# A change to a kernel

A Trainium2 kernel in raw Bass. Each change is traced through the code before it is run; then its result is given, and at the end why.

## The inputs

From the reference program:

~~~python
D_MODEL = 1024
BATCH = 1
SEQ = 512
DEPTH = 1
D_MIX = D_MODEL
A_HEADS = 8
A_HEAD_DIM = 64
A_WIDTH = A_HEADS * A_HEAD_DIM
IDX_HEADS = 8
IDX_DIM = 32
TOPK_MAX = 256
B_HEADS = 8
B_NOPE_DIM = 64
B_ROPE_DIM = 32
B_V_DIM = 64
B_WIDTH = B_HEADS * B_V_DIM
Q_LORA = 256
KV_LORA = 128
ROPE_THETA = 10000.0
Q_BLOCK = 128
DEEPNORM_ALPHA = (2 * DEPTH) ** 0.25
DEEPNORM_BETA = (8 * DEPTH) ** -0.25
LN_EPS = 1e-5
RMS_EPS = 1e-6
IN_SPLITS = (A_WIDTH, A_WIDTH, A_WIDTH, A_WIDTH, IDX_HEADS * IDX_DIM, IDX_DIM, IDX_HEADS,
             Q_LORA, KV_LORA, B_ROPE_DIM, B_WIDTH)
D_IN = sum(IN_SPLITS)
kernel_name = "hymba_dsa_mla_deepnorm_layer"
_drawn_inputs = setup_inputs
def setup_inputs(seed: int = 0) -> dict:
    key = jax.random.key(seed)
    ks = jax.random.split(key, 10)
    x = jax.random.normal(ks[0], (BATCH, SEQ, D_MODEL), jnp.float32)
    positions = jnp.broadcast_to(jnp.arange(SEQ, dtype=jnp.int32), (BATCH, SEQ))
    col_scale = jnp.concatenate([
        jnp.ones((2 * A_WIDTH,), jnp.float32),
        jnp.full((A_WIDTH,), DEEPNORM_BETA, jnp.float32),
        jnp.ones((D_IN - 3 * A_WIDTH,), jnp.float32)])
    w_in = jax.random.normal(ks[1], (DEPTH, D_MODEL, D_IN), jnp.float32) * (D_MODEL ** -0.5) * col_scale
    q_norm_g = 1.0 + 0.01 * jax.random.normal(ks[2], (DEPTH, Q_LORA), jnp.float32)
    w_uq = jax.random.normal(ks[3], (DEPTH, Q_LORA, B_HEADS * (B_NOPE_DIM + B_ROPE_DIM)), jnp.float32) * (Q_LORA ** -0.5)
    kv_norm_g = 1.0 + 0.01 * jax.random.normal(ks[4], (DEPTH, KV_LORA), jnp.float32)
    ukv_scale = jnp.concatenate([jnp.ones((B_NOPE_DIM,), jnp.float32),
                                 jnp.full((B_V_DIM,), DEEPNORM_BETA, jnp.float32)])
    w_ukv = (jax.random.normal(ks[5], (DEPTH, KV_LORA, B_HEADS, B_NOPE_DIM + B_V_DIM), jnp.float32)
             * (KV_LORA ** -0.5) * ukv_scale).reshape(DEPTH, KV_LORA, B_HEADS * (B_NOPE_DIM + B_V_DIM))
    w_out = jax.random.normal(ks[6], (DEPTH, D_MIX, D_MODEL), jnp.float32) * (D_MIX ** -0.5) * DEEPNORM_BETA
    ln_g = 1.0 + 0.01 * jax.random.normal(ks[7], (DEPTH, D_MODEL), jnp.float32)
    ln_b = 0.01 * jax.random.normal(ks[8], (DEPTH, D_MODEL), jnp.float32)
    return {"x": x, "positions": positions, "w_in": w_in, "q_norm_g": q_norm_g,
            "w_uq": w_uq, "kv_norm_g": kv_norm_g, "w_ukv": w_ukv, "w_out": w_out,
            "ln_g": ln_g, "ln_b": ln_b}
def setup_inputs(seed=0):
    import zlib
    import numpy as np
    out = dict(_drawn_inputs(seed))
    spreads = {}
    factors = {'q_norm_g': 8.0, 'w_uq': 3.33, 'kv_norm_g': 8.0, 'ln_g': 5.73, 'ln_b': 5.982}
    for name, (base, spread) in spreads.items():
        noise = np.random.default_rng([zlib.crc32(name.encode()), seed]).standard_normal(out[name].shape)
        drawn = base * np.exp(spread * noise) if base else spread * noise
        out[name] = __import__('jax').numpy.asarray(drawn.astype(out[name].dtype))
    for name, factor in factors.items():
        out[name] = (out[name] * factor).astype(out[name].dtype)
    return out
~~~

## The kernel

This version passes the check below. Parts that the changes do not touch are left out, as marked.

~~~python
import numpy as np
import concourse.bass as bass
from concourse import mybir
from contextlib import ExitStack
P = 128
SEQ, D_MODEL = 512, 1024
TT = SEQ // P
KT = D_MODEL // P
A_HEADS, A_DIM = 8, 64
A_WIDTH = A_HEADS * A_DIM
IDX_HEADS, IDX_DIM = 8, 32
TOP_K = min(256, SEQ // 4)
B_HEADS, NOPE, ROPE_D, V_DIM = 8, 64, 32, 64
# ... lines 14 to 18 left out
BANK = 512
FREQ_A, FREQ_B = A_DIM // 2, ROPE_D // 2
# ... lines 21 to 23 left out
def build(nc, x, xT, positions, freqs, w_in, q_norm_g, w_uq, kv_norm_g, w_ukv, w_out, ln_g, ln_b, out):
    f32, f32r, i32 = mybir.dt.float32, mybir.dt.float32r, mybir.dt.int32
    ACT, ALU = mybir.ActivationFunctionType, mybir.AluOpType
    c0 = 4 * A_WIDTH
    N_IDX = IDX_HEADS * IDX_DIM + IDX_DIM + IDX_HEADS
    N_LAT = Q_LORA + KV_LORA + ROPE_D
    GROUPS = [(c0, N_IDX), (c0 + N_IDX, N_LAT), (0, BANK), (A_WIDTH, BANK), (2 * A_WIDTH, BANK),
              (3 * A_WIDTH, BANK), (c0 + N_IDX + N_LAT, BANK)]
    G_IDX, G_LAT, G_Q, G_K, G_V, G_GA, G_GB = range(7)
# ... lines 33 to 37 left out
    LOADS = [(w_in_v[:, 2 * q:2 * q + 2, c:c + n], n) for c, n in GROUPS for q in range(KT // 2)]
    C_UQN = 2 * len(LOADS)
    LOADS.append((w_uq_v[:, :, 0:B_HEADS * NOPE], B_HEADS * NOPE))
    C_UQP = 2 * len(LOADS)
    LOADS.append((w_uq_v[:, :, B_HEADS * NOPE:B_HEADS * B_QK], B_HEADS * ROPE_D))
    C_UKN = 2 * len(LOADS)
    C_UKV = C_UKN + 1
    LOADS.append((w_ukv_v, BANK))
    C_OUT = 2 * len(LOADS)
    LOADS += [(w_out_v[:, k], BANK) for k in range(KT)]
# ... lines 48 to 50 left out
    def width(c):
        return LOADS[c // 2][1]
    ORDER = [3, 2, 1, 0]
    HEADS = A_HEADS
# ... lines 55 to 60 stand in the diff
        return v, m, h, (m + 1) * P
    O_AFTER = [NU_A + HEADS * (i + 1) + OT_AT - T_LAG for i in range(TT - 1)] + [NU]
    slots = []
    for u in range(NU + 1):
        if u < NU:
            slots.append(u)
        for i in range(TT):
            for b in range(2):
                if u == O_AFTER[i] + b * (i < TT - 1):
                    slots.append((i, b))
    OUT_AT = [NU_A + HEADS * (i + 1) + OT_AT + 2 for i in range(TT)]
# ... lines 72 to 77 stand in the diff
    x_hi = sb("x_hi", 0, [P, KT, SEQ], f32r)
    x_lo = sb("x_lo", 16, [P, KT, SEQ], f32r)
    qbT = sb("qbT", 0, [B_QK, B_HEADS, SEQ])
    kaT_swap = sb("kaT_swap", 178, [P, A_HEADS, SEQ], f32r)
    wo_lo_a = sb("wo_lo_a", 178, [P, KT // 2, 2, BANK], f32r)
    w_hi = sb("w_hi", 32, [P, RING, BANK], f32r)
    w_lo = sb("w_lo", 48, [P, RING, BANK], f32r)
    wo_hi = sb("wo_hi", 32, [P, KT, 2, BANK], f32r)
    w_raw = sb("w_raw", 64, [P, RING, BANK])
    qpe_tok = sb("qpe_tok", 76, [P, TT, B_HEADS * ROPE_D])
    x_res = sb("x_res", 64, [P, 2, D_MODEL])
    lng = sb("lng", 72, [P, D_MODEL])
    lnb = sb("lnb", 76, [P, D_MODEL])
    iqT = sb("iqT", 80, [P, IDX_HEADS, SEQ - P], f32r)
    ikT = sb("ikT", 92, [P, SEQ], f32r)
    latT_hi = sb("latT_hi", 80, [P, QL_T + 1, SEQ], f32r)
# ... lines 94 to 99 stand in the diff
    x_raw = sb("x_raw", 98, [P, KT, SEQ])
    iq_st = sb("iq_st", 98, [P, TT - 1, IDX_HEADS, 4, IDX_DIM])
    ik_st = sb("ik_st", 110, [P, TT, 4, IDX_DIM])
    kaT = sb("kaT", 98, [P, A_HEADS, SEQ], f32r)
    wo_lo_b = sb("wo_lo_b", 98, [P, KT // 2, 2, BANK], f32r)
    q_tok = sb("q_tok", 114, [P, TT, A_WIDTH])
    k_tok = sb("k_tok", 122, [P, TT, A_WIDTH])
    kbT = sb("kbT", 114, [B_QK, B_HEADS, SEQ])
    relu = sb("relu", 130, [P, 4, BANK])
    q_tmp = sb("q_tmp", 130, [P, 2, BANK])
    vb = sb("vb", 130, [P, TT, B_HEADS * V_DIM])
    idx_tok = sb("idx_tok", 138, [P, TT, N_IDX])
    lat_tok = sb("lat_tok", 143, [P, TT, N_LAT])
    gate = sb("gate", 138, [P, TT, D_MODEL])
# ... lines 114 to 131 stand in the diff
        return y_last if i == TT - 1 else y
    SCORE_AT = {1: 0, 2: 2 * P, 3: 5 * P}
    at = 0
    def col(n):
# ... lines 136 to 142 left out
    neg_max, row_sum, rinv = col(8), col(NU), col(HEADS)
    stats, aggr, rstd = col(24), col(3), col(1)
    minus_half, unused = col(2 * TT), col(1)
    with ExitStack() as ctx:
        ps = ctx.enter_context(nc.psum_tensor("ps", [P, 8, BANK], f32))
        acc, side = ps[:, 0:4], ps[:, 4:8]
        ps_o, ps_y, ps_s, ps_pT = ps[:, 0:2], ps[:, 2:4], ps[:, 4:6], ps[:, 6:8]
        def sem(name):
            return ctx.enter_context(nc.semaphore(name))
        x_loaded = [sem(f"x_loaded{i}") for i in range(5)]
        w_loaded = [sem(f"w_loaded{i}") for i in range(RPAIR)]
        pos_loaded, norm_g_loaded, ln_loaded = sem("pos_loaded"), sem("norm_g_loaded"), sem("ln_loaded")
        xres_loaded = [sem(f"xres_loaded{i}") for i in range(2)]
        kaT_swapped, kpe_copied, stored = sem("kaT_swapped"), sem("kpe_copied"), sem("stored")
        const_ready = sem("const_ready")
        x_hi_ready, x_lo_ready = sem("x_hi_ready"), sem("x_lo_ready")
        w_hi_ready, w_lo_ready = sem("w_hi_ready"), sem("w_lo_ready")
        warm_ready = sem("warm_ready")
        wo_hi_ready = sem("wo_hi_ready")
        wo_lo_ready = sem("wo_lo_ready")
        chunk_used = sem("chunk_used")
        acc_ready = sem("acc_ready")
        side_ready = sem("side_ready")
        acc_read = [sem(f"acc_read{i}") for i in range(4)]
        side_read = [sem(f"side_read{i}") for i in range(4)]
        trig_arg_ready, trig_ready = sem("trig_arg_ready"), sem("trig_ready")
        idx_split = sem("idx_split")
        relu_used = sem("relu_used")
        lat_ms_ready, lat_rs_ready = sem("lat_ms_ready"), sem("lat_rs_ready")
        lat_normed, lat_hi_ready = sem("lat_normed"), sem("lat_hi_ready")
        kpe_rotated, qpe_rotated = sem("kpe_rotated"), sem("qpe_rotated")
        q_step, q_rotated = sem("q_step"), sem("q_rotated")
        k_rotated = sem("k_rotated")
        a_hi_ready = sem("a_hi_ready")
        bias_ready = sem("bias_ready")
# ... lines 178 to 183 stand in the diff
        var_ready, rstd_ready = sem("var_ready"), sem("rstd_ready")
        dve_step = sem("dve_step")
        block = ctx.enter_context(nc.Block())
        F_IQ, F_IK = 0, 2 * (TT - 1)
        F_LOGIT = F_IK + 1
        F_LAT = F_LOGIT + (TT - 1) * IDX_HEADS
        F_QT = F_LAT + QL_T + 1
# ... lines 191 to 196 left out
        A_END = A_VB + TT
        A_QPET, A_KPET = A_END + 2, A_END + 6
        def seen(n):
            return 2 * (n // 4)
        def last_seen(fills, bank):
            return seen([n for n in fills if n % 4 == bank][-1]) + 2
        ACC_LAST = [last_seen([*range(A_END), A_QPET, A_QPET + 1, A_KPET], b) for b in range(4)]
        SIDE_LAST = [last_seen(range(F_END), b) for b in range(4)]
        def wait_chunk_used(eng, c):
            g, k = divmod(c, KT)
            if k < KT - 1:
                eng.wait_ge(chunk_used, (KT - 1) * g + k + 1)
            else:
                eng.wait_ge(acc_ready, TT * (g + 1))
        def wait_tok(eng, g, m):
            eng.wait_ge(acc_read[m], 2 * (g + 1))
# ... lines 213 to 218 stand in the diff
            else:
                eng.wait_ge(w_hi_ready, C_OUT + j - RING + 1)
        @block.sync
        def _(sp):
            def load(q):
                if q >= RPAIR and 2 * q < C_OUT + RING:
                    sp.wait_ge(w_lo_ready, 2 * (q - RPAIR) + 2)
                elif q >= RPAIR:
                    sp.wait_ge(w_lo_ready, C_OUT + q - RPAIR - C_OUT // 2 + 1)
                    sp.wait_ge(wo_lo_ready, q - RPAIR - C_OUT // 2 + 1)
                src, n = LOADS[q]
                s = 2 * (q % RPAIR)
                sp.dma_start(w_raw[:, s:s + 2, 0:n], src).then_inc(w_loaded[q % RPAIR], 16)
            xT_v = xT.rearrange("(k p) t -> p k t", p=P)
            for q, (a, b) in enumerate(((0, 1), (1, 2), (2, 4), (4, 6), (6, 8))):
# ... lines 234 to 243 left out
            for n in range(F_KT, F_END):
                sp.wait_ge(side_read[n % 4], seen(n) + 2)
                h = 2 * (n - F_KT)
                for a in range(2):
                    sp.dma_start(kaT_swap[A_DIM * a:A_DIM * (a + 1), h:h + 2, :].bitcast(f32),
                                 kaT[A_DIM * (1 - a):A_DIM * (2 - a), h:h + 2, :].bitcast(f32)).then_inc(kaT_swapped, 16)
# ... lines 250 to 252 left out
            sp.wait_ge(acc_read[2], ACC_LAST[2])
            sp.dma_start(kbT[NOPE:B_QK, 1:B_HEADS, :],
                         kbT[NOPE:B_QK, 0:1, :].broadcast_to([ROPE_D, B_HEADS - 1, SEQ])).then_inc(kpe_copied, 16)
# ... lines 256 to 259 left out
            sp.dma_start(lng[:, :], ln_g.broadcast_to([P, D_MODEL])).then_inc(ln_loaded, 16)
            sp.dma_start(lnb[:, :], ln_b.broadcast_to([P, D_MODEL])).then_inc(ln_loaded, 16)
# ... lines 262 to 273 left out
        def _(pool):
# ... lines 275 to 283 left out
            def rotate_queries(m):
# ... lines 285 to 288 left out
                src, t1, t2 = (v.rearrange("p (h a f) -> p h a f", a=2, f=FREQ_A)
# ... lines 290 to 293 left out
                for a in range(2):
                    pool.tensor_tensor(t1[:, :, a], src[:, :, a], cos, ALU.mult).then_inc(q_step, 1)
                    pool.tensor_tensor(t2[:, :, a], src[:, :, 1 - a], sin, ALU.mult).then_inc(q_step, 1)
                pool.wait_ge(q_step, 4 * (m + 1))
                pool.tensor_tensor(src[:, :, 0], t1[:, :, 0], t2[:, :, 0], ALU.subtract).then_inc(q_rotated, 1)
                pool.tensor_tensor(src[:, :, 1], t1[:, :, 1], t2[:, :, 1], ALU.add).then_inc(q_rotated, 1)
            for c in range(C_OUT):
# ... lines 301 to 303 left out
                pool.tensor_tensor(w_lo[:, s, 0:n], w_raw[:, s, 0:n], w_hi[:, s, 0:n], ALU.subtract).then_inc(w_lo_ready, 1)
# ... lines 305 to 308 left out
                if c in Q_ROTATE_AT:
                    rotate_queries(Q_ROTATE_AT.index(c))
            for m in range(TT):
# ... lines 312 to 316 left out
                n = B_HEADS * ROPE_D
                src, t1, t2 = (v.rearrange("p (h a f) -> p h a f", a=2, f=FREQ_B)
                               for v in (qpe_tok[:, m, :], tmp[:, 0, 0:n], tmp[:, 1, 0:n]))
                cos, sin = (trig[:, j, m, FREQ_A:NFREQ].unsqueeze(1).broadcast_to([P, B_HEADS, FREQ_B]) for j in (1, 0))
                for a in range(2):
                    pool.tensor_tensor(t1[:, :, a], src[:, :, a], cos, ALU.mult).then_inc(q_step, 1)
                    pool.tensor_tensor(t2[:, :, a], src[:, :, 1 - a], sin, ALU.mult).then_inc(q_step, 1)
# ... lines 324 to 329 stand in the diff
                wait_wo_hi(pool, c - C_OUT)
                if k == 0:
                    pool.wait_ge(scores_ready, NU_A)
                pool.tensor_tensor(wo_lo(k, 0), w_raw[:, c % RING, :], wo_hi[:, k, 0], ALU.subtract).then_inc(w_lo_ready, 1)
# ... lines 334 to 337 left out
        def _(act):
            act.dma_start(w_raw[:, 0:2, 0:N_IDX], LOADS[0][0]).then_inc(w_loaded[0], 16)
            def split_hi(c):
                n, s = width(c), c % RING
                act.wait_ge(w_loaded[(c // 2) % RPAIR], 16 * (c // 2 // RPAIR + 1))
                if c >= C_OUT:
                    k, half = divmod(c - C_OUT, 2)
                    dst = wo_hi[:, k, half]
                else:
                    dst = w_hi[:, s, 0:n]
                    if c >= RING:
                        wait_chunk_used(act, c - RING)
                act.activation(dst, w_raw[:, s, 0:n], ACT.Copy).then_inc(w_hi_ready, 1)
            def evac_group(g):
                dst = {G_IDX: idx_tok, G_LAT: lat_tok, G_Q: q_tok, G_K: k_tok, G_V: va}.get(g, gate)
                off = A_WIDTH if g == G_GB else 0
                n = GROUPS[g][1]
                if g == G_GA:
# ... lines 356 to 358 left out
                for m in range(TT):
                    act.wait_ge(acc_ready, TT * g + m + 1)
                    act.activation(dst[:, m, off:off + n], acc[:, m, 0:n],
                                   ACT.Silu if g in (G_GA, G_GB) else ACT.Copy).then_inc(acc_read[m], 2)
            for k in range(KT):
                act.wait_ge(x_loaded[k if k < 2 else 1 + k // 2], 16)
                act.activation(x_hi[:, k, :], x_raw[:, k, :], ACT.Copy).then_inc(x_hi_ready, 1)
                split_hi(k)
            def evac_idxT(n):
                act.wait_ge(side_ready, n + 1)
                if n < F_IK:
                    m, quad = divmod(n, 2)
                    dst = iqT[:, 4 * quad:4 * quad + 4, m * P:(m + 1) * P]
                else:
                    dst = ikT[:, :].rearrange("p (a b) -> p a b", a=4)
                act.activation(dst, side[:, n % 4].rearrange("p (a b) -> p a b", a=4), ACT.Copy).then_inc(side_read[n % 4], 2)
            def relu_unit(i):
                n, N = F_LOGIT + i, (2 + i // IDX_HEADS) * P
# ... lines 377 to 379 left out
                act.activation(relu[:, i % 4, 0:N], side[:, n % 4, 0:N], ACT.Relu, scale=IDX_DIM ** -0.5).then_inc(side_read[n % 4], 2)
# ... lines 381 to 387 left out
            def high_parts(first, i):
                dst, n = (qaT if first == F_QT else kaT), first + i
                act.wait_ge(side_ready, n + 1)
                for a in range(2):
                    rows = slice(A_DIM * a, A_DIM * (a + 1))
                    act.activation(dst[rows, 2 * i + a, :], side[rows, n % 4], ACT.Copy).then_inc(a_hi_ready, 1)
# ... lines 394 to 430 left out
            for m in range(TT):
                act.wait_ge(acc_ready, A_QPE + m + 1)
                act.activation(qpe_tok[:, m, :], acc[:, m, 0:B_HEADS * ROPE_D], ACT.Copy).then_inc(acc_read[m], 2)
            act.wait_ge(const_ready, 5)
            act.activation(unused, minus_half[:, 0:1], ACT.Exp)
            def evac_qpeT(j):
                quad, r = divmod(j, 2)
                act.wait_ge(acc_ready, A_END + quad + 1)
                ins = act.activation(qbT[NOPE:B_QK, 4 * quad + r, :], ps_y[32 * r:32 * r + 32, quad], ACT.Copy)
                if r == 1:
                    ins.then_inc(acc_read[2 + quad], 1)
            def exp_unit(u):
                N = unit(u)[3]
                act.wait_ge(masked_ready, u + 1)
                act.activation(probs[:, u % NPROBS, 0:N], probs[:, u % NPROBS, 0:N], ACT.Exp, bias=neg_max[:, u % 8:u % 8 + 1],
                               scale=-1.0, accum_out=row_sum[:, u:u + 1]).then_inc(probs_ready, 1)
            for first, dst in ((A_QN, qbT), (A_KN, kbT)):
                for p in range(4):
                    act.wait_ge(acc_ready, first + p + 1)
                    act.activation(dst[0:NOPE, 2 * p, :], acc[0:NOPE, p], ACT.Copy).then_inc(acc_read[p], 1)
# ... lines 451 to 453 left out
            for m in range(TT):
                act.wait_ge(acc_ready, A_VB + m + 1)
                act.activation(vb[:, m, :], acc[:, m], ACT.Copy).then_inc(acc_read[m], 2)
            def copy_probsT(u):
                N = unit(u)[3]
# ... lines 459 to 478 stand in the diff
                    evac_qpeT(u - PET_AT - 1)
                if u == PET_AT + 7:
                    act.wait_ge(acc_ready, A_END + 3)
# ... lines 482 to 489 stand in the diff
            def step(ins):
                ins.then_inc(dve_step, 1)
                count[0] += 1
                return count[0]
            def after(ins):
                dve.wait_ge(dve_step, step(ins))
            V = nc.vector
            def x_low(k):
                dve.wait_ge(x_loaded[k if k < 2 else 1 + k // 2], 16)
                dve.wait_ge(x_hi_ready, k + 1)
                V.tensor_tensor(x_lo[:, k, :], x_raw[:, k, :], x_hi[:, k, :], ALU.subtract).then_inc(x_lo_ready, 1)
# ... lines 501 to 510 left out
            after(V.tensor_copy(pos_f, pos_i[:, :]))
            for half in range(2):
                dst = ang[:, half * nt:(half + 1) * nt].rearrange("p (t f) -> p t f", t=TT)
                last = step(V.tensor_tensor(dst, pos_f.unsqueeze(2).broadcast_to([P, TT, NFREQ]),
                                            freq_sb[:, :].unsqueeze(1).broadcast_to([P, TT, NFREQ]), ALU.mult))
            dve.wait_ge(dve_step, last)
            for half in range(2):
                s = slice(half * nt, (half + 1) * nt)
                last = step(V.tensor_scalar(turns[:, s], ang[:, s], float(1 / two_pi), 0.25 * half, ALU.mult, ALU.add))
# ... lines 520 to 529 left out
            def rope(dst, src, m, heads, half, f0, wait=None):
# ... lines 531 to 551 left out
            for m in range(TT):
# ... lines 553 to 566 left out
                V.tensor_tensor(kst[:, 2:4].bitcast(f32r), k3, kst[:, 0:2], ALU.subtract).then_inc(idx_split, 1)
            dve.wait_ge(idx_split, TT)
            for m in range(TT):
                wait_tok(dve, G_LAT, m)
                for j, (a, b) in enumerate(((0, Q_LORA), (Q_LORA, Q_LORA + KV_LORA))):
                    src = lat_tok[:, m, a:b]
# ... lines 573 to 581 left out
            for m in range(TT):
                for j, (a, b) in enumerate(((0, Q_LORA), (Q_LORA, Q_LORA + KV_LORA))):
                    last = V.tensor_scalar(lat_tok[:, m, a:b], lat_tok[:, m, a:b], lat_r[:, 2 * m + j:2 * m + j + 1],
                                           None, ALU.mult).then_inc(lat_normed, 1)
# ... lines 586 to 589 left out
            for i in range((TT - 1) * IDX_HEADS):
                m, h = 1 + i // IDX_HEADS, i % IDX_HEADS
                N = (m + 1) * P
# ... lines 593 to 597 left out
                V.scalar_tensor_tensor(out=sc, in0=relu[:, i % 4, 0:N], scalar=iw[:, m * IDX_HEADS + h:m * IDX_HEADS + h + 1],
                                       in1=causal[:, SEQ - N:SEQ] if h == 0 else sc, op0=ALU.mult,
                                       op1=ALU.add).then_inc(relu_used, 1)
# ... lines 601 to 611 left out
            V.tensor_scalar(score[:, :], score[:, :], TAKEN, NEG, ALU.not_equal, ALU.mult).then_inc(bias_ready, 1)
            for t in range(QL_T + 1):
                n = F_LAT + t
                dve.wait_ge(lat_hi_ready, t + 1)
                V.scalar_tensor_tensor(out=latT_lo[:, t, :], in0=side[:, n % 4], scalar=gq[:, t:t + 1] if t < QL_T else gkv,
                                       in1=latT_hi[:, t, :], op0=ALU.mult, op1=ALU.subtract).then_inc(side_read[n % 4], 2)
# ... lines 618 to 621 left out
            for first, dst in ((F_QT, qaT), (F_KT, kaT)):
                for h in range(A_HEADS):
                    n, a = first + h // 2, h % 2
                    rows, low = slice(A_DIM * a, A_DIM * (a + 1)), slice(A_DIM * (1 - a), A_DIM * (2 - a))
                    dve.wait_ge(a_hi_ready, 2 * (n - F_QT) + a + 1)
                    ins = V.tensor_tensor(dst[low, h, :], side[rows, n % 4], dst[rows, h, :], ALU.subtract)
                    if a == 1:
                        ins.then_inc(side_read[n % 4], 2)
            def evac_qpeT(j):
# ... lines 631 to 633 left out
                if r == 1:
                    ins.then_inc(acc_read[2 + quad], 1)
            def mask_unit(u):
                v, m, h, N = unit(u)
                a = v < TT
                bias = spans[m - 1] if a and m > 0 else causal[:, SEQ - N:SEQ]
                scale = (A_DIM if a else B_QK) ** -0.5
                dve.wait_ge(scores_ready, u + 1)
                if u == 0:
                    dve.wait_ge(bias_ready, 1)
                if u >= NPROBS:
                    dve.wait_ge(transposed, slot_of[u - NPROBS] + 1)
                V.tensor_tensor_reduce(out=probs[:, u % NPROBS, 0:N], in0=ps_s[:, u % 2, 0:N], in1=bias, scale=-scale,
                                       scalar=3.0e38, op0=ALU.add, op1=ALU.min,
                                       accum_out=neg_max[:, u % 8:u % 8 + 1]).then_inc(masked_ready, 1)
            for first, dst in ((A_QN, qbT), (A_KN, kbT)):
                for p in range(4):
                    dve.wait_ge(acc_ready, first + p + 1)
                    V.tensor_copy(dst[0:NOPE, 2 * p + 1, :], acc[NOPE:P, p]).then_inc(acc_read[p], 1)
# ... lines 653 to 655 left out
            def normalise(v):
                dve.wait_ge(pv_done, HEADS * (v + 1))
                after(V.reciprocal(rinv, row_sum[:, HEADS * v:HEADS * (v + 1)]))
                V.tensor_tensor(o_norm[:, :].rearrange("p (h d) -> p h d", h=HEADS),
                                ps_o[:, v % 2].rearrange("p (h d) -> p h d", h=HEADS),
                                rinv.unsqueeze(2).broadcast_to([P, HEADS, A_DIM]), ALU.mult).then_inc(o_ps_read, 1)
            def apply_gate(v):
# ... lines 663 to 675 stand in the diff
                if j == 0:
                    dve.wait_ge(acc_ready, A_END)
                V.tensor_copy(wo_hi[:, j // 2, j % 2], w_raw[:, c % RING, :]).then_inc(wo_hi_ready, 1)
            def wo_low(k):
# ... lines 680 to 682 left out
                if k == 0:
                    dve.wait_ge(scores_ready, NU_A)
                V.tensor_tensor(wo_lo(k, 1), w_raw[:, c % RING, :], wo_hi[:, k, 1], ALU.subtract).then_inc(wo_lo_ready, 1)
            def ln_residual(i, b):
                cols, v = PIECES[i][b], y_of(i)
                src = out_ps(i, b)
# ... lines 689 to 693 left out
                V.scalar_tensor_tensor(out=v[:, cols], in0=x_res[:, i % 2, cols], scalar=ALPHA, in1=src,
                                       op0=ALU.mult, op1=ALU.add).then_inc(out_ps_read, 1)
                dve.wait_ge(out_ps_read, 2 * i + b + 1)
                n = BANK if i < TT - 1 else BANK // 2
                for a in range(cols.start // n, cols.stop // n):
                    step(V.bn_stats(stats[:, 6 * a:6 * a + 6], v[:, a * n:(a + 1) * n]))
            def ln_stats(i):
                dve.wait_ge(dve_step, count[0])
                after(V.bn_aggr(aggr[:, 0:2], stats[:, 0:12 if i < TT - 1 else 24]))
                V.tensor_scalar(aggr[:, 2:3], aggr[:, 1:2], LN_EPS, None, ALU.add).then_inc(var_ready, 1)
            def ln_centre(i, b):
# ... lines 705 to 707 left out
                step(V.scalar_tensor_tensor(out=v[:, cols], in0=v[:, cols], scalar=aggr[:, 0:1], in1=lng[:, cols],
                                            op0=ALU.subtract, op1=ALU.mult))
            def ln_scale(i, b):
# ... lines 711 to 713 left out
                V.scalar_tensor_tensor(out=v[:, cols], in0=v[:, cols], scalar=rstd, in1=lnb[:, cols],
                                       op0=ALU.mult, op1=ALU.add).then_inc(y_ready, 1)
# ... lines 716 to 718 left out
                        (u + 9, lambda: ln_centre(t, 0)), (u + 10, lambda: ln_centre(t, 1)),
                        (u + 10, lambda: ln_scale(t, 0)), (u + 11, lambda: ln_scale(t, 1))]
            for u in range(NU):
                if u >= 2:
# ... lines 723 to 732 stand in the diff
                    wo_high(u - WO_EARLY)
                if 0 <= u - NU_A < 4:
# ... lines 735 to 753 stand in the diff
                    ln_residual(t, b)
                ln_stats(t)
                for b in pieces:
                    ln_centre(t, b)
# ... lines 758 to 760 left out
        def _(pe):
            mm = nc.tensor.matmul
            def products(dst, pairs, start, stop):
                for j, (a, b) in enumerate(pairs):
                    ins = mm(dst, a, b, start=start and j == 0, stop=stop and j == len(pairs) - 1)
                return ins
            def group(g, beside=None):
                n = GROUPS[g][1]
                for k in range(KT):
                    c = KT * g + k
                    s = c % RING
                    if c == 0:
                        pe.wait_ge(x_hi_ready, 1)
                        pe.wait_ge(w_hi_ready, 1)
                        for j, (xp, wp) in enumerate(((x_hi, w_hi), (x_lo, w_hi), (x_hi, w_lo))):
                            if j > 0:
                                pe.wait_ge((x_lo_ready, w_lo_ready)[j - 1], 1)
                            for m in range(TT):
                                ins = mm(acc[:, m, 0:n], xp[:, 0, m * P:(m + 1) * P], wp[:, 0, 0:n], start=j == 0, stop=False)
# ... lines 780 to 786 left out
                    for m in range(TT):
                        if k == 0 and g > 0:
                            pe.wait_ge(acc_read[m], 2 * g)
# ... lines 790 to 803 left out
            def idx_transposes(n):
# ... lines 805 to 807 left out
                bank = fill(n)
                for j in range(4):
                    if n < F_IK:
                        m, quad = divmod(n, 2)
                        src = iq_st[:, m, 4 * quad + j].rearrange("p a d -> p (a d)")
                    else:
                        src = ik_st[:, j].rearrange("p a d -> p (a d)")
                    ins = nc.tensor.transpose(bank[:, j * P:(j + 1) * P], src, ident[:, :])
                ins.then_inc(side_ready, 1)
            def idx_logits(i):
                m, h = 1 + i // IDX_HEADS, i % IDX_HEADS
                N = (m + 1) * P
                bank = fill(F_LOGIT + i)
# ... lines 821 to 823 left out
                mm(bank[:, 0:N], iqT[:, h, (m - 1) * P:m * P], ikT[:, 0:N], start=True, stop=True).then_inc(side_ready, 1)
            def lat_transposes():
                pe.wait_ge(lat_normed, 2 * TT)
                for t in range(QL_T + 1):
                    bank = fill(F_LAT + t)
# ... lines 829 to 831 left out
            def a_transposes(first, i):
                src, bank = (q_tok if first == F_QT else k_tok), fill(first + i)
# ... lines 834 to 867 left out
            for m in range(TT):
                pe.wait_ge(acc_read[m], seen(A_QPE + m))
# ... lines 870 to 875 left out
            for p in range(4):
                pe.wait_ge(acc_read[p], seen(A_QN + p))
# ... lines 878 to 882 left out
            def scores(u):
                v, m, h, N = unit(u)
# ... lines 885 to 887 left out
                else:
                    pe.wait_ge(masked_ready, u - 1)
# ... lines 890 to 898 left out
                else:
                    if u == NU_A:
                        for p in range(4):
                            pe.wait_ge(acc_read[p], ACC_LAST[p])
                        pe.wait_ge(kpe_copied, 16)
                    ins = mm(ps_s[:, b, 0:N], qbT[:, h, t], kbT[:, h, 0:N], start=True, stop=True)
                ins.then_inc(scores_ready, 1)
# ... lines 906 to 908 left out
            for p in range(4):
                pe.wait_ge(acc_read[p], seen(A_KN + p))
                s, cols = C_UKN % RING, slice(p * P, (p + 1) * P)
                products(acc[:, p], ((w_hi[:, s, cols], latT_hi[:, QL_T, :]), (w_hi[:, s, cols], latT_lo[:, QL_T, :]),
                                     (w_lo[:, s, cols], latT_hi[:, QL_T, :])), True, True).then_inc(acc_ready, 1)
            def qpe_transposes():
                pe.wait_ge(qpe_rotated, 2 * TT)
                for quad in range(2):
                    pe.wait_ge(acc_read[2 + quad], seen(A_QPET + quad))
# ... lines 918 to 920 left out
            def kpe_transposes():
                pe.wait_ge(kpe_rotated, TT)
                pe.wait_ge(acc_read[2], seen(A_KPET))
# ... lines 924 to 926 left out
            for m in range(TT):
                pe.wait_ge(acc_read[m], seen(A_VB + m))
                s, t0 = C_UKV % RING, slice(m * P, (m + 1) * P)
                products(acc[:, m], ((latT_hi[:, QL_T, t0], w_hi[:, s, :]), (latT_hi[:, QL_T, t0], w_lo[:, s, :]),
                                     (latT_lo[:, QL_T, t0], w_hi[:, s, :])), True, True).then_inc(acc_ready, 1)
# ... lines 932 to 942 stand in the diff
                bank = slot(slot_of[u])
                pe.wait_ge(probs_ready, u + 1)
                for j in range(m + 1):
                    ins = nc.tensor.transpose(bank[:, j * P:(j + 1) * P], probs[:, u % NPROBS, j * P:(j + 1) * P], ident[:, :])
# ... lines 947 to 970 stand in the diff
            def out_products(i, a, z):
                last = i == TT - 1
                for n in range(a, z):
                    b, r = divmod(n, 3 * KT)
                    k, j = divmod(r, 3)
                    cols = PIECES[i][b]
                    half, wcols = cols.start // BANK, slice(cols.start % BANK, cols.start % BANK + cols.stop - cols.start)
                    if b == 0 and j == 0 and k in (0, KT // 2):
                        pe.wait_ge(oT_hi_ready, 2 * i + 1 + (k > 0))
                        pe.wait_ge(oT_lo_ready, 2 * i + 1 + (k > 0))
# ... lines 981 to 983 left out
                            pe.wait_ge(wo_lo_ready, KT)
                    if r == 0:
                        if last:
# ... lines 987 to 993 stand in the diff
                            pe.wait_ge(out_ps_read, 2 * i - 1 + b)
                    o, w = ((0, wo_hi[:, k, half]), (0, wo_lo(k, half)), (1, wo_hi[:, k, half]))[j]
                    ins = mm(out_ps(i, b), oT[i % 2][:, o, k, :], w[:, wcols], start=(r == 0), stop=(r == 3 * KT - 1))
                    if r == 3 * KT - 1:
                        ins.then_inc(out_ps_ready, 1)
            oT = (oT0, oT1)
            NSTEP = 6 * KT
            per = NSTEP // HEADS
            for u in range(NU + PV_LAG):
                if 2 <= u < NU:
                    scores(u)
                if 0 <= u - T_LAG < NU:
                    transposes(u - T_LAG)
                if u - PV_LAG >= 0:
                    outputs(u - PV_LAG)
# ... lines 1009 to 1012 left out
                i, j = divmod(u - NU_A, HEADS)
                if 0 < i < TT and OT_AT <= j < OT_AT + 2:
                    o_transposes(i - 1, j - OT_AT)
                for t in range(TT - 1):
                    if 0 <= u - OUT_AT[t] < HEADS:
                        out_products(t, per * (u - OUT_AT[t]), per * (u - OUT_AT[t] + 1))
            done = per * (NU + PV_LAG - OUT_AT[TT - 2])
            out_products(TT - 2, done, NSTEP - LAST_STEPS)
            for b in range(2):
                o_transposes(TT - 1, b)
            out_products(TT - 2, NSTEP - LAST_STEPS, NSTEP)
            out_products(TT - 1, 0, 3 * KT * len(PIECES[TT - 1]))
# ... lines 1025 to 1031 stand in the diff
WO_EARLY, WO_LATE = 12, 36
Q_ROTATE_AT = [28, 33, 38, 43]
def kernel(**inputs):
    import concourse.bacc as bacc
# ... lines 1036 to 1038 left out
    uq = a["w_uq"][0].reshape(Q_LORA, B_HEADS, B_QK)
    ukv = a["w_ukv"][0].reshape(KV_LORA, B_HEADS, NOPE + V_DIM)
    def parts(w, n):
        return np.concatenate([w[:, :, :n].reshape(w.shape[0], -1), w[:, :, n:].reshape(w.shape[0], -1)], axis=1)
    freqs = np.concatenate([np.float32(10000.0) ** (-np.arange(0, d, 2, dtype=np.float32) / np.float32(d))
                            for d in (A_DIM, ROPE_D)]).astype(np.float32)
# ... lines 1045 to 1065 left out
~~~

## The check

Each version is built for the chip and then run in the instruction-level simulator with its race detector on. The run must end, and the outputs must be finite and agree with the reference within bounds. A version can fail by a data race, a semaphore race, a deadlock, NaN or inf, wrong values, a read of memory that it has not written, or a refusal by the build. The simulator fills memory that was never written with NaN and refuses most reads of bytes that still belong to an earlier tile. The race detector takes semaphore waits and drains, with what follows from them, as order. Queue order serves between TensorE's matmuls and transposes, except in the row-tile case below; on another engine it does not order a compute instruction's write after an earlier compute instruction's read, whatever the distance. It also counts as data races, when nothing orders them, two engines on one PSUM bank and 32-partition quadrant, reads included; two matmuls from different row tiles of one tiling mode into one bank and quadrant; and two Pool instructions in which different Q7 cores both read or both write the same 16 partitions, the cores being counted from each operand's start partition. A wait on an engine's compute instruction covers its earlier compute instructions. Most reads of SBUF or PSUM bytes last written under another tensor's name are refused, padding included.

## Change 1, to the kernel above

~~~diff
--- before.py
+++ after.py
@@ -55,6 +55,7 @@
     NU_A = TT * HEADS
     NU = 2 * NU_A
     NPASS = 2 * TT
+    NPAIR = TT * B_HEADS // 2
     def unit(u):
         v, h = divmod(u, HEADS)
         m = ORDER[v % TT]
@@ -72,6 +73,9 @@
     PIECES = [[slice(0, BANK), slice(BANK, D_MODEL)]] * (TT - 1) + [[slice(0, BANK), slice(BANK, BANK + BANK // 2),
                                                                     slice(BANK + BANK // 2, D_MODEL)]]
     slot_of = {x: n for n, x in enumerate(slots)}
+    VB_ORDER = [0, 1, 3, 2]
+    PAIR_AT = {NU_A + 2 * g + 2 + PV_LAG: g for g in range(NPAIR) if NU_A + 2 * g + 2 + PV_LAG < NU}
+    PAIRS_LATE = NPAIR - len(PAIR_AT)
     base = -(-nc.sbuf_base // 64) * 64
     def sb(name, kib, shape, dt=f32):
         return nc.alloc_sbuf_tensor_at(name, shape, dt, offset=base + int(kib * 1024))
@@ -94,6 +98,7 @@
     latT_lo = sb("latT_lo", 86, [P, QL_T + 1, SEQ], f32r)
     oT0 = sb("oT0", 80, [P, 2, KT, P], f32r)
     o_norm = sb("o_norm", 92, [P, A_WIDTH])
+    obT = sb("obT", 92, [P, B_HEADS // 2, P])
     tmp = sb("tmp", 94, [P, 2, BANK])
     y = sb("y", 94, [P, D_MODEL])
     y_last = sb("y_last", 0, [P, D_MODEL])
@@ -114,18 +119,22 @@
     warm = sb("warm", 154, [P, P])
     va = sb("va", 154, [P, TT, A_WIDTH])
     qaT = sb("qaT", 162, [P, A_HEADS, SEQ], f32r)
-    oT1 = sb("oT1", 162, [P, 2, KT, P], f32r)
+    oT1 = sb("oT1", 24, [P, 2, KT, P], f32r)
+    probsT_b = sb("probsT_b", 162, [P, 3, 2, BANK], f32r)
+    vb_parts = [sb(f"vb_parts{j}", kib, [P, B_HEADS // 2, 4, V_DIM], f32r) for j, kib in enumerate((174, 196, 130, 88))]
     probs = sb("probs", 16, [P, NPROBS, BANK])
     trig_tmp = sb("trig_tmp", 178, [P, 2, 2 * TT * NFREQ])
     probsT = sb("probsT", 26, [P, 3, BANK])
     causal = sb("causal", 194, [P, SEQ])
     score = sb("score", 196, [P, (2 + 3 + 4) * P])
+    half_sum = sb("half_sum", 200, [P, 2, 2, P])
     trig = sb("trig", 200.5, [P, 2, TT, NFREQ])
     ident = sb("ident", 202, [P, P])
     kpe_tok = sb("kpe_tok", 202.5, [P, TT, ROPE_D])
     small = sb("small", 203, [P, 256])
     pos_i = sb("pos_i", 204, [P, TT], i32)
     freq_sb = sb("freq_sb", 204.25, [P, NFREQ])
+    crossed = sb("crossed", 204.5, [P, 2, P])
     def wo_lo(k, half):
         return (wo_lo_a if k < KT // 2 else wo_lo_b)[:, k % (KT // 2), half]
     def y_of(i):
@@ -178,6 +187,10 @@
         scores_ready, masked_ready, probs_ready = sem("scores_ready"), sem("masked_ready"), sem("probs_ready")
         transposed, probsT_copied = sem("transposed"), sem("probsT_copied")
         pv_done = sem("pv_done")
+        probsT_lo_ready = sem("probsT_lo_ready")
+        vb_hi_ready, vb_lo_dve, vb_lo_pool = sem("vb_hi_ready"), sem("vb_lo_dve"), sem("vb_lo_pool")
+        pair_read, pair_crossed, pair_merged = sem("pair_read"), sem("pair_crossed"), sem("pair_merged")
+        gate_scaled, obT_ready = sem("gate_scaled"), sem("obT_ready")
         o_ps_read, o_ready = sem("o_ps_read"), sem("o_ready")
         oT_hi_ready, oT_lo_ready = sem("oT_hi_ready"), sem("oT_lo_ready")
         out_ps_ready, out_ps_read, y_ready = sem("out_ps_ready"), sem("out_ps_read"), sem("y_ready")
@@ -213,6 +226,8 @@
         def out_ps(i, b):
             bank = (ps_s[:, 0], ps_s[:, 1], ps_o[:, 0])[b] if i == TT - 1 else ps_y[:, b]
             return bank[:, 0:PIECES[i][b].stop - PIECES[i][b].start]
+        def pair_done(g):
+            return NU_A + 2 * (g + 1)
         def wait_wo_hi(eng, j):
             if j < RING:
                 eng.wait_ge(wo_hi_ready, j + 1)
@@ -324,6 +339,10 @@
                 pool.wait_ge(q_step, 4 * (TT + m + 1))
                 pool.tensor_tensor(src[:, :, 0], t1[:, :, 0], t2[:, :, 0], ALU.subtract).then_inc(qpe_rotated, 1)
                 pool.tensor_tensor(src[:, :, 1], t1[:, :, 1], t2[:, :, 1], ALU.add).then_inc(qpe_rotated, 1)
+            for n, j in enumerate((3, 2)):
+                pool.wait_ge(vb_hi_ready, VB_ORDER.index(j) + 1)
+                pool.tensor_tensor(vb_parts[j][:, :, 1:3], vb[:, j, :].rearrange("p (q a d) -> p q a d", a=2, d=V_DIM),
+                                   vb_parts[j][:, :, 0:4:3], ALU.subtract).then_inc(vb_lo_pool, 1)
             for k in range(KT):
                 c = C_OUT + 2 * k
                 pool.wait_ge(w_loaded[(c // 2) % RPAIR], 16 * (c // 2 // RPAIR + 1))
@@ -459,20 +478,45 @@
                 act.wait_ge(transposed, slot_of[u] + 1)
                 if u >= 3:
                     act.wait_ge(pv_done, u - 2)
-                act.activation(probsT[:, u % 3, 0:N], ps_pT[:, slot_of[u] % 2, 0:N], ACT.Copy).then_inc(probsT_copied, 1)
+                dst = probsT[:, u % 3, 0:N] if u < NU_A else probsT_b[:, u % 3, 0, 0:N]
+                act.activation(dst, ps_pT[:, slot_of[u] % 2, 0:N], ACT.Copy).then_inc(probsT_copied, 1)
             def copy_oT_hi(i, b):
                 n = slot_of[i, b]
                 if i >= 2 and b == 0:
                     act.wait_ge(out_ps_ready, 2 * (i - 1))
-                act.wait_ge(transposed, n + 1)
-                act.activation((oT0, oT1)[i % 2][:, 0, 4 * b:4 * b + 4, :],
-                               ps_pT[:, n % 2].rearrange("p (a b) -> p a b", a=4), ACT.Copy).then_inc(oT_hi_ready, 1)
+                if b == 0:
+                    act.wait_ge(transposed, n + 1)
+                    src = ps_pT[:, n % 2].rearrange("p (a b) -> p a b", a=4)
+                else:
+                    act.wait_ge(obT_ready, i + 1)
+                    src = obT[:, :, :]
+                act.activation((oT0, oT1)[i % 2][:, 0, 4 * b:4 * b + 4, :], src, ACT.Copy).then_inc(oT_hi_ready, 1)
+            def vb_high(n):
+                j = VB_ORDER[n]
+                if n == 0:
+                    act.wait_ge(scores_ready, NU_A)
+                    act.wait_ge(masked_ready, NU_A)
+                if j == 2:
+                    act.wait_ge(vb_lo_dve, 2)
+                act.activation(vb_parts[j][:, :, 0:4:3], vb[:, j, :].rearrange("p (q a d) -> p q a d", a=2, d=V_DIM),
+                               ACT.Copy).then_inc(vb_hi_ready, 1)
+            def cross_pair(g):
+                act.wait_ge(pair_read, g + 1)
+                if g >= 2:
+                    act.wait_ge(pair_merged, 2 * (g - 1))
+                act.activation(crossed[0:V_DIM, g % 2], half_sum[V_DIM:P, g % 2, 0], ACT.Copy).then_inc(pair_crossed, 1)
+                act.activation(crossed[V_DIM:P, g % 2], half_sum[0:V_DIM, g % 2, 1], ACT.Copy).then_inc(pair_crossed, 1)
             for u in range(NU + T_LAG):
                 if u >= T_LAG:
                     copy_probsT(u - T_LAG)
                 i, j = divmod(u - NU_A, HEADS)
-                if 0 < i < TT and OT_AT <= j < OT_AT + 2:
-                    copy_oT_hi(i - 1, j - OT_AT)
+                if 0 < i < TT and j == OT_AT:
+                    copy_oT_hi(i - 1, 0)
+                if 0 < i < TT and j == OT_AT + 2:
+                    copy_oT_hi(i - 1, 1)
+                g = PAIR_AT.get(u - 1)
+                if g is not None:
+                    cross_pair(g)
                 if 2 <= u < NU:
                     exp_unit(u)
                 if 0 <= u - PET_AT - 1 < 4:
@@ -482,8 +526,15 @@
                     act.activation(kbT[NOPE:B_QK, 0, :], ps_y[0:ROPE_D, 0], ACT.Copy).then_inc(acc_read[2], 2)
                 if 0 <= u - WO_LATE < RING:
                     split_hi(C_OUT + RING + u - WO_LATE)
-            for b in range(2):
-                copy_oT_hi(TT - 1, b)
+                if u == NU_A:
+                    for n in range(TT - 1):
+                        vb_high(n)
+                if u == NU_A + 2:
+                    vb_high(TT - 1)
+            for g in range(NPAIR - PAIRS_LATE, NPAIR):
+                cross_pair(g)
+            copy_oT_hi(TT - 1, 0)
+            copy_oT_hi(TT - 1, 1)
         @block.vector
         def _(dve):
             count = [0]
@@ -663,13 +714,51 @@
                 m = ORDER[v % TT]
                 cols = slice(A_WIDTH * (v // TT), A_WIDTH * (v // TT + 1))
                 dve.wait_ge(o_ps_read, v + 1)
-                wait_tok(dve, G_GB if v >= TT else G_GA, m)
+                wait_tok(dve, G_GA, m)
                 V.tensor_tensor(gate[:, m, cols], o_norm[:, :], gate[:, m, cols], ALU.mult).then_inc(o_ready, 1)
             def copy_oT_lo(i, b):
                 dst = (oT0, oT1)[i % 2]
                 dve.wait_ge(oT_hi_ready, 2 * i + b + 1)
-                V.tensor_tensor(dst[:, 1, 4 * b:4 * b + 4, :], ps_pT[:, slot_of[i, b] % 2].rearrange("p (a b) -> p a b", a=4),
-                                dst[:, 0, 4 * b:4 * b + 4, :], ALU.subtract).then_inc(oT_lo_ready, 1)
+                src = ps_pT[:, slot_of[i, b] % 2].rearrange("p (a b) -> p a b", a=4) if b == 0 else obT[:, :, :]
+                V.tensor_tensor(dst[:, 1, 4 * b:4 * b + 4, :], src, dst[:, 0, 4 * b:4 * b + 4, :],
+                                ALU.subtract).then_inc(oT_lo_ready, 1)
+            def probs_low(u):
+                N, w = unit(u)[3], u % 3
+                dve.wait_ge(probsT_copied, u + 1)
+                V.tensor_tensor(probsT_b[:, w, 1, 0:N], ps_pT[:, slot_of[u] % 2, 0:N], probsT_b[:, w, 0, 0:N],
+                                ALU.subtract).then_inc(probsT_lo_ready, 1)
+            def vb_low(n):
+                j = VB_ORDER[n]
+                dve.wait_ge(vb_hi_ready, n + 1)
+                V.tensor_tensor(vb_parts[j][:, :, 1:3], vb[:, j, :].rearrange("p (q a d) -> p q a d", a=2, d=V_DIM),
+                                vb_parts[j][:, :, 0:4:3], ALU.subtract).then_inc(vb_lo_dve, 1)
+            def read_pair(g):
+                dve.wait_ge(pv_done, pair_done(g))
+                bank = ps_o[:, g % 2].rearrange("p (h a t) -> p h t a", h=2, a=2)
+                if g >= 2:
+                    dve.wait_ge(pair_merged, 2 * (g - 1))
+                V.tensor_reduce(half_sum[:, g % 2], bank, mybir.AxisListType.X, ALU.add).then_inc(pair_read, 1)
+            def merge_pair(g):
+                dve.wait_ge(pair_crossed, 2 * (g + 1))
+                if g % 4 == 0 and g > 0:
+                    dve.wait_ge(oT_lo_ready, 2 * (g // 4))
+                for a in range(2):
+                    rows = slice(V_DIM * a, V_DIM * (a + 1))
+                    V.tensor_tensor(obT[rows, g % 4], half_sum[rows, g % 2, a], crossed[rows, g % 2],
+                                    ALU.add).then_inc(pair_merged, 1)
+            def scale_gate(v):
+                m = ORDER[v % TT]
+                dve.wait_ge(probs_ready, HEADS * (v + 1))
+                after(V.reciprocal(rinv, row_sum[:, HEADS * v:HEADS * (v + 1)]))
+                wait_tok(dve, G_GB, m)
+                g3 = gate[:, m, A_WIDTH:].rearrange("p (h d) -> p h d", h=HEADS)
+                V.tensor_tensor(g3, g3, rinv.unsqueeze(2).broadcast_to([P, HEADS, V_DIM]), ALU.mult).then_inc(gate_scaled, 1)
+            def gate_obT(i):
+                n = slot_of[i, 1]
+                dve.wait_ge(transposed, n + 1)
+                dve.wait_ge(pair_merged, 8 * (i + 1))
+                V.tensor_tensor(obT[:, :, :], obT[:, :, :], ps_pT[:, n % 2].rearrange("p (a b) -> p a b", a=4),
+                                ALU.mult).then_inc(obT_ready, 1)
             def wo_high(j):
                 c = C_OUT + j
                 dve.wait_ge(w_loaded[(c // 2) % RPAIR], 16 * (c // 2 // RPAIR + 1))
@@ -723,10 +812,16 @@
                     mask_unit(u)
                 v, j = divmod(u, HEADS)
                 i = v - TT
-                if v > 0 and j == PV_LAG:
+                if 0 < v <= TT and j == PV_LAG:
                     normalise(v - 1)
-                if v > 0 and j == (PV_LAG + 1 if v <= TT else PV_LAG):
+                if 0 < v <= TT and j == PV_LAG + 1:
                     apply_gate(v - 1)
+                if v > TT and j == 2:
+                    scale_gate(v - 1)
+                if NU_A < u <= NU_A + 2:
+                    vb_low(u - NU_A - 1)
+                if u - T_LAG >= NU_A:
+                    probs_low(u - T_LAG)
                 if 0 <= u - PET_AT - 1 < 4:
                     evac_qpeT(u - PET_AT - 1)
                 if 0 <= u - WO_EARLY < RING:
@@ -735,19 +830,32 @@
                     wo_low(u - NU_A)
                 if 0 <= u - WO_LATE - 3 < RING and (u - WO_LATE - 3) % 2 == 0:
                     wo_low(4 + (u - WO_LATE - 3) // 2)
-                if 0 < i and OT_AT <= j < OT_AT + 2:
-                    copy_oT_lo(i - 1, j - OT_AT)
+                if 0 < i and j == OT_AT:
+                    copy_oT_lo(i - 1, 0)
+                if 0 < i and j == OT_AT + 1:
+                    gate_obT(i - 1)
+                if 0 < i and j == OT_AT + 2:
+                    copy_oT_lo(i - 1, 1)
+                if u in PAIR_AT:
+                    read_pair(PAIR_AT[u])
+                if u - 1 in PAIR_AT:
+                    merge_pair(PAIR_AT[u - 1])
                 for t in range(TT - 2):
                     for at_u, take in ln_schedule(t):
                         if at_u == u:
                             take()
+            for u in range(NU, NU + T_LAG):
+                probs_low(u - T_LAG)
             for at_u, take in ln_schedule(TT - 3):
                 if at_u >= NU:
                     take()
-            normalise(NPASS - 1)
-            apply_gate(NPASS - 1)
-            for b in range(2):
-                copy_oT_lo(TT - 1, b)
+            scale_gate(NPASS - 1)
+            for g in range(NPAIR - PAIRS_LATE, NPAIR):
+                read_pair(g)
+                merge_pair(g)
+            copy_oT_lo(TT - 1, 0)
+            gate_obT(TT - 1)
+            copy_oT_lo(TT - 1, 1)
             for t in range(TT - 2, TT):
                 pieces = range(len(PIECES[t]))
                 for b in pieces:
@@ -932,11 +1040,13 @@
             def slot(n):
                 if n < 2:
                     pe.wait_ge(side_read[2 + n], SIDE_LAST[2 + n])
-                elif isinstance(slots[n - 2], int):
+                elif not isinstance(slots[n - 2], int):
+                    i, b = slots[n - 2]
+                    pe.wait_ge(*((oT_lo_ready, 2 * i + 1), (obT_ready, i + 1))[b])
+                elif slots[n - 2] < NU_A:
                     pe.wait_ge(probsT_copied, slots[n - 2] + 1)
                 else:
-                    i, b = slots[n - 2]
-                    pe.wait_ge(oT_lo_ready, 2 * i + b + 1)
+                    pe.wait_ge(probsT_lo_ready, slots[n - 2] - NU_A + 1)
                 return ps_pT[:, n % 2]
             def transposes(u):
                 v, m, h, N = unit(u)
@@ -947,24 +1057,43 @@
                 ins.then_inc(transposed, 1)
             def outputs(u):
                 v, m, h, N = unit(u)
-                if h == 0:
-                    if v < 2:
-                        pe.wait_ge(acc_read[v], ACC_LAST[v])
+                if v < TT:
+                    if h == 0:
+                        if v < 2:
+                            pe.wait_ge(acc_read[v], ACC_LAST[v])
+                        else:
+                            pe.wait_ge(o_ps_read, v - 1)
+                        if v == 0:
+                            for t in range(TT):
+                                wait_tok(pe, G_V, t)
+                    pe.wait_ge(probsT_copied, u + 1)
+                    for j in range(m + 1):
+                        ins = mm(ps_o[:, v % 2, h * A_DIM:(h + 1) * A_DIM], probsT[:, u % 3, j * P:(j + 1) * P],
+                                 va[:, j, h * A_DIM:(h + 1) * A_DIM], start=(j == 0), stop=(j == m))
+                    ins.then_inc(pv_done, 1)
+                    return
+                g, a = divmod(u - NU_A, 2)
+                if a == 0:
+                    if g < 2:
+                        pe.wait_ge(o_ps_read, TT - 1 + g)
                     else:
-                        pe.wait_ge(o_ps_read, v - 1)
-                    if v == 0:
-                        for t in range(TT):
-                            wait_tok(pe, G_V, t)
-                pe.wait_ge(probsT_copied, u + 1)
-                vals = va if v < TT else vb
+                        pe.wait_ge(pair_read, g - 1)
+                    if g == 0:
+                        pe.wait_ge(vb_lo_dve, 2)
+                        pe.wait_ge(vb_lo_pool, 2)
+                pe.wait_ge(probsT_lo_ready, u - NU_A + 1)
                 for j in range(m + 1):
-                    ins = mm(ps_o[:, v % 2, h * A_DIM:(h + 1) * A_DIM], probsT[:, u % 3, j * P:(j + 1) * P],
-                             vals[:, j, h * A_DIM:(h + 1) * A_DIM], start=(j == 0), stop=(j == m))
+                    ins = mm(ps_o[:, g % 2, 2 * P * a:2 * P * (a + 1)],
+                             vb_parts[j][:, h // 2, 2 * a:2 * a + 2].rearrange("p a d -> p (a d)"),
+                             probsT_b[:, u % 3, :, j * P:(j + 1) * P], start=(j == 0), stop=(j == m))
                 ins.then_inc(pv_done, 1)
             def o_transposes(i, b):
                 m = ORDER[i]
                 bank = slot(slot_of[i, b])
-                pe.wait_ge(o_ready, TT + i + 1)
+                if b == 0:
+                    pe.wait_ge(o_ready, i + 1)
+                else:
+                    pe.wait_ge(gate_scaled, i + 1)
                 for j in range(4):
                     ins = nc.tensor.transpose(bank[:, j * P:(j + 1) * P], gate[:, m, (4 * b + j) * P:(4 * b + j + 1) * P], ident[:, :])
                 ins.then_inc(transposed, 1)
@@ -987,7 +1116,7 @@
                             if b < 2:
                                 pe.wait_ge(masked_ready, NU)
                             else:
-                                pe.wait_ge(o_ps_read, NPASS - 1)
+                                pe.wait_ge(pair_read, NPAIR - 1)
                         elif i == 0:
                             pe.wait_ge(acc_read[2 + b], ACC_LAST[2 + b])
                         else:
@@ -1025,7 +1154,7 @@
 LAST_STEPS = 6
 NWARM = 9
 T_LAG, PV_LAG = 2, 4
-NPROBS = 5
+NPROBS = 4
 OT_AT = 5
 QT_AT, KT_AT = 4, 4
 PET_AT = 8
~~~

### Trace

1. Hunks in diff order.
   - `NPAIR` = 16.
   - `VB_ORDER`, `PAIR_AT`, `PAIRS_LATE`: key NU_A+2g+6, kept below NU.
   - `obT` is placed at 92 KiB.
   - `oT1` moves from 162 to 24. New: `probsT_b` at 162, four `vb_parts`, `half_sum` at 200, `crossed` at 204.5.
   - Nine new semaphores; `pair_done`.
   - Pool, ACT and DVE split vb into high and low parts.
   - ACT redirects probsT copies, crosses pairs and reads `obT` for b=1.
   - DVE gains `probs_low`, `read_pair`, `merge_pair`, `scale_gate`, `gate_obT`.
   - PE changes `slot`, `outputs`, `o_transposes` and the last out wait.
   - `NPROBS` goes 5 to 4.

2. Space, in KiB.
   - `probs` 16–24, `oT1` 24–32, `wo_hi` from 32.
   - `probsT_b` is 3·2·512·4 B = 12, so 162–174; `vb_parts0` 174–178; `kaT_swap`/`wo_lo_a` from 178.
   - `vb_parts1` 196–200, `half_sum` 200–202, `ident` at 202.
   - `vb_parts2` 130–134 lies over vb tiles 0 and 1. `vb_parts3` 88–92 sits above `oT0` (80–88); `obT` 92–94; `y` from 94.
   - `freq_sb` ends at 204.44; `crossed` ends at 205.5. The base is unseen; against about 208 usable, 2.5 KiB remain.

3. Does `vb_parts` clobber live bytes? `vb_high(0)` waits `scores_ready` 32 and `masked_ready` 32, so A-pass reads of `qaT` and `score` are finished. PE issued the products that read `latT_lo` before its loop, so part 3 is also behind that wait. Part 2 overwrites vb tiles 0 and 1: `act.wait_ge(vb_lo_dve, 2)` follows DVE's reads, which waited for `vb_hi_ready` 2 and thus ACT's own reads. Vb tile 2 is at 134–136, untouched. ACT reading vb it wrote itself: PE's transposes in the loop waited on `probs_ready` of exps after those evacuations, and `scores_ready` 32 comes later. Ordered.

4. Layout. `0:4:3` puts high parts in slots 0 and 3; `1:3` puts low parts in 1 and 2. For a=0 the weights are (hi, lo), for a=1 (lo, hi). Both PE column halves multiply (p_hi | p_lo), N=256, into columns 256a onward of one bank. Each chain ends before the next `start`, so clearing bits loses nothing. The reduction over a gives `half_sum[:, g%2]` shape [128, 2, 128]. Rows 64–127 of half 0 are the even head's low part; rows 0–63 of half 1 are the odd head's. `cross_pair` moves exactly those, and `merge_pair` adds `half_sum[rows, g % 2, a]`. Rows become feature order within a pair, matching the transposed gate. `scale_gate` carries 1/row_sum. The values agree.

5. Could `ps_o` be overwritten early? g=0 waits `o_ps_read` 3 (v=2, bank 0); g=1 waits 4 (v=3, bank 1). A middle trip, g=5, waits `pair_read` 4, meaning g=3 of the same bank is read. The last output piece takes bank 0 and waits `pair_read` 15, so g=14 is read; g=15 is in bank 1.

6. `ps_pT` banks. ACT copies, DVE's `probs_low` waits `probsT_copied`, and `slot` now waits `probsT_lo_ready`, so two engines never share the bank unordered. For (i,1) only DVE reads, and the next user waits `obT_ready`. At the boundary, unit 34 looks back to unit 32 and waits 1; unit 33 looks back to 31 and uses the old semaphore. These match.

7. Reuse of `probsT_b`: ACT waits `pv_done` u-2; DVE's half writes after ACT's copy. With `NPROBS` 4, mask u waits the transpose of u-4, issued at PE trip u-2, before the mask is needed. No cycle there.

8. `obT` over `o_norm`: the last `apply_gate` is at DVE u=37, `read_pair(0)` at 38, `merge_pair(0)` at 39. The merge waits `pair_crossed`, which ACT raises after `pair_read`; that covers `apply_gate`. Before g=4 (u=47) the merge waits `oT_lo_ready` 2, and `copy_oT_lo(0,1)` stands earlier in that trip. For g=8 and 12 the counts are 4 and 6 at u=55 and 63, same order. `half_sum` and `crossed` reuse wait `pair_merged` 2(g-1). `half_sum` also covers the end of `score` and `trig`; `pv_done` 34 follows masked units and PE's `qpe_rotated` and `kpe_rotated` waits.

9. Is `rinv` rewritten before its earlier read ends? `scale_gate(4)` follows `apply_gate(3)`, which waited on the multiply through `o_ps_read`. Before `scale_gate(5)`, `gate_obT(0)` waited a transpose that itself waited `gate_scaled` 1. Later passes repeat this.

10. `oT1` at 24 overlies `probsT` (26–32). Its first write is tile 1, near u=53, after a transpose PE issued beyond all A outputs. Tile 3 waits `out_ps_ready` 4, so tile 1's use is over.

11. Deadlock, trips 44–47. PE 45 issues transposes(43) and (0,0); ACT 45 copies, then crosses g=3; DVE 45 merges it. PE 46 issues (0,1) after `gate_scaled` 1 from DVE 42. DVE 46 runs `gate_obT(0)`, needing `pair_merged` 8, already issued. ACT 47 copies b=1. Unit 46's slot at PE 48 needs `obT_ready` 1: available. Pool waits vb part 2 (ACT trip 34) before wo work needed from about 36.

12. Tail. `PAIR_AT` holds g=0 to 12, so three remain late. DVE runs `probs_low(62)` and `(63)`, the residual norm steps, `scale_gate(7)`, then pairs 13–15. PE's pair 15 waits `pair_read` 14, given after pair 13. Does PE trip 63 wait `out_ps_read` 3 from a residual placed after `probs_low(62)`? The first schedule entries are left out. Tile 1's first output piece ends at trip 58 and the printed centring is at u+9, so a residual before NU is consistent, but it cannot be proved from print.

13. Operands: every DVE op has one PSUM input at most; merges start inputs in the same quadrant; Pool touches SBUF only. The 3-D moving operand against a 2-D output of 256 is equal in count; the Trainium skill does not say that shapes must match.

14. Weighing: no fault was found on printed lines. The riskiest access is `vb_parts2` over vb, closed by `act.wait_ge(vb_lo_dve, 2)`. Residual doubt rests on the hidden schedule, the SBUF base and the builder's shape check. The forecast is a pass.

Verdict before the run: it passes the check (chance of passing: 77 in 100).

### Result

The version passed the check.

## Why change 1 passed

A near version deadlocked:

~~~text
DeadlockException: Deadlock detected!
simulate(): machine quiescent with 9 timeline(s) still parked — deadlock:
  Core 0: ACT waits for DVE, DVE waits for ACT.
  Core 0: ACT is stuck at I-1133 (Activation, kernel.py:501): vb_lo_dve (Sem159) is 1 and must be >= 2. DVE I-2078 (TensorTensor, kernel.py:733) would add 1, but comes 1 instruction after I-2076, where DVE is stuck.
  Core 0: DVE is stuck at I-2076 (TensorTensor, kernel.py:728): probsT_copied (Sem155) is 32 and must be >= 33. ACT I-1136 (Activation, kernel.py:482) would add 1, but comes 2 instructions after I-1133, where ACT is stuck; 31 more instructions would add to it.
[cut]
~~~

From that version to this one:

~~~diff
--- before.py
+++ after.py
@@ -530,9 +530,9 @@
                     for n in range(TT - 1):
                         vb_high(n)
-                if u == NU_A + 1:
+                if u == NU_A + 2:
                     vb_high(TT - 1)
-            copy_oT_hi(TT - 1, 0)
             for g in range(NPAIR - PAIRS_LATE, NPAIR):
                 cross_pair(g)
+            copy_oT_hi(TT - 1, 0)
             copy_oT_hi(TT - 1, 1)
         @block.vector
@@ -819,8 +819,8 @@
                 if v > TT and j == 2:
                     scale_gate(v - 1)
+                if NU_A < u <= NU_A + 2:
+                    vb_low(u - NU_A - 1)
                 if u - T_LAG >= NU_A:
                     probs_low(u - T_LAG)
-                if NU_A < u <= NU_A + 2:
-                    vb_low(u - NU_A - 1)
                 if 0 <= u - PET_AT - 1 < 4:
                     evac_qpeT(u - PET_AT - 1)
@@ -845,14 +845,14 @@
                         if at_u == u:
                             take()
+            for u in range(NU, NU + T_LAG):
+                probs_low(u - T_LAG)
             for at_u, take in ln_schedule(TT - 3):
                 if at_u >= NU:
                     take()
-            for u in range(NU, NU + T_LAG):
-                probs_low(u - T_LAG)
             scale_gate(NPASS - 1)
-            copy_oT_lo(TT - 1, 0)
             for g in range(NPAIR - PAIRS_LATE, NPAIR):
                 read_pair(g)
                 merge_pair(g)
+            copy_oT_lo(TT - 1, 0)
             gate_obT(TT - 1)
             copy_oT_lo(TT - 1, 1)
~~~

The place that could most easily break is the hand-off between ACT and DVE as the second half of the passes starts. `vb_high` for j = 2 must stay behind `act.wait_ge(vb_lo_dve, 2)`, because `vb_parts2` overwrites vb tiles 0 and 1, which `vb_low(0)` and `vb_low(1)` read. Each engine issues in order, so that wait also holds back every later ACT instruction.

In the near version ACT met the wait at trip 33 (`u == NU_A + 1`). DVE ran `vb_low(0)` at trip 33, then at trip 34 placed `probs_low(32)` before `vb_low(1)`. `probs_low(32)` waits for `probsT_copied` 33, which comes from `copy_probsT(32)` at the head of ACT's trip 34, behind the blocked wait. The message shows both sides: `vb_lo_dve` is 1 and must be 2; `probsT_copied` is 32 and must be 33.

Here `if u == NU_A + 2:` puts `vb_high(TT - 1)` after that copy, and `vb_low` stands before `probs_low` in DVE's trip. Either edit alone appears to break this cycle (not run). The deciding rule, in-order issue with blocking waits, follows from the code and the message. The reordered tail lies beyond where the near run stopped, so that run tests nothing there.

On a chip. No chip run of this version is shown, and a pass in the simulator leaves that open.

The trace in hindsight. The forecast was right. Steps 4 to 8 support the pass with counts that recompute, such as g = 4 merging at trip 47; the 13 pairs in `PAIR_AT` of step 12 recompute too. Step 3 came closest to the real risk, reading `act.wait_ge(vb_lo_dve, 2)` as protection for vb tiles 0 and 1. It did not follow that wait as a possible cycle, and step 11 ran trips 44–47, not 32–34, where the near version stopped. The closure of the main liveness risk is therefore missing. Step 2 rested on an unseen base, step 12 on left-out `ln_schedule` lines and step 13 on an operand shape. The pass settles these for the build and the simulator only.

To carry over. When a change makes two in-order engines wait on each other within a few loop trips, list for each wait which increments the other engine issues before it is itself blocked, at the first trips where the new work starts.
